# A change to a kernel

A Trainium2 kernel in Tile for eight cores. Each change is traced through the code before it is run; then its result is given, and at the end why.

## The inputs

From the reference program:

~~~python
D_MODEL = 2048
BATCH = 1
SEQ = 512
DEPTH = 1
MIX_WIDTH = D_MODEL
DIFF_WIDTH = MIX_WIDTH // 2
MLA_WIDTH = MIX_WIDTH - DIFF_WIDTH
DH_DIFF = 64
DV_DIFF = 2 * DH_DIFF
H_DIFF = DIFF_WIDTH // DV_DIFF
QK_NOPE = 128
QK_ROPE = 64
QK_HEAD = QK_NOPE + QK_ROPE
V_MLA = 128
H_MLA = MLA_WIDTH // V_MLA
Q_LORA = 512
KV_LORA = 256
ROPE_THETA = 10000.0
D_FF = ((8 * D_MODEL + 3 * 256 - 1) // (3 * 256)) * 256
REL_BUCKETS = 32
REL_MAX_DIST = 128
Q_BLOCK = 128
EPS = 1e-6
Q_DIFF_COLS = H_DIFF * 2 * DH_DIFF
K_DIFF_COLS = H_DIFF * 2 * DH_DIFF
V_DIFF_COLS = H_DIFF * DV_DIFF
IN_COLS = Q_DIFF_COLS + K_DIFF_COLS + V_DIFF_COLS + Q_LORA + KV_LORA + QK_ROPE
kernel_name = "hybrid_diffattn_mla_adaln_encoder"
_drawn_inputs = setup_float32
def setup_float32(seed: int = 0) -> dict:
    key = jax.random.key(0)
    ks = jax.random.split(key, 24)
    f32 = jnp.float32
    L = DEPTH
    def w(k, shape, fan_in, scale=1.0):
        return jax.random.normal(k, shape, f32) * (scale * fan_in ** -0.5)
    def gain(k, shape):
        return 1.0 + 0.02 * jax.random.normal(k, shape, f32)
    return {
        "x": jax.random.normal(ks[0], (BATCH, SEQ, D_MODEL), f32),
        "c": jax.random.normal(ks[1], (BATCH, D_MODEL), f32),
        "rel_bias": 0.5 * jax.random.normal(ks[2], (REL_BUCKETS, H_DIFF), f32),
        "w_ada": w(ks[3], (L, D_MODEL, 6 * D_MODEL), D_MODEL, 0.5),
        "b_ada": 0.1 * jax.random.normal(ks[4], (L, 6 * D_MODEL), f32),
        "g_norm1": gain(ks[5], (L, D_MODEL)),
        "w_in": w(ks[6], (L, D_MODEL, IN_COLS), D_MODEL),
        "g_q_diff": gain(ks[7], (L, DH_DIFF)),
        "g_k_diff": gain(ks[8], (L, DH_DIFF)),
        "lambda_vecs": 0.1 * jax.random.normal(ks[9], (L, 4, DH_DIFF), f32),
        "g_subln": gain(ks[10], (L, DV_DIFF)),
        "g_q_a": gain(ks[11], (L, Q_LORA)),
        "w_q_b": w(ks[12], (L, Q_LORA, H_MLA * QK_HEAD), Q_LORA),
        "g_kv_a": gain(ks[13], (L, KV_LORA)),
        "w_kv_b": w(ks[14], (L, KV_LORA, H_MLA * (QK_NOPE + V_MLA)), KV_LORA),
        "g_q_mla": gain(ks[15], (L, QK_HEAD)),
        "g_k_mla": gain(ks[16], (L, QK_HEAD)),
        "w_out": w(ks[17], (L, MIX_WIDTH, D_MODEL), MIX_WIDTH),
        "g_norm2": gain(ks[18], (L, D_MODEL)),
        "w_gate": w(ks[19], (L, D_MODEL, D_FF), D_MODEL),
        "w_up": w(ks[20], (L, D_MODEL, D_FF), D_MODEL),
        "w_down": w(ks[21], (L, D_FF, D_MODEL), D_FF),
    }
def setup_float32(seed=0):
    import zlib
    import numpy as np
    out = dict(_drawn_inputs(seed))
    spreads = {}
    factors = {'rel_bias': 3.503,
     'g_norm1': 8.0,
     'g_q_diff': 8.0,
     'g_k_diff': 8.0,
     'lambda_vecs': 8.0,
     'g_subln': 24.239,
     'g_q_a': 8.0,
     'w_q_b': 3.462,
     'g_kv_a': 8.0,
     'g_q_mla': 8.0,
     'g_k_mla': 8.0,
     'g_norm2': 8.0}
    for name, (base, spread) in spreads.items():
        noise = np.random.default_rng([zlib.crc32(name.encode()), seed]).standard_normal(out[name].shape)
        drawn = base * np.exp(spread * noise) if base else spread * noise
        out[name] = __import__('jax').numpy.asarray(drawn.astype(out[name].dtype))
    for name, factor in factors.items():
        out[name] = (out[name] * factor).astype(out[name].dtype)
    return out
def setup_inputs():
    return {k: jnp.asarray(v).astype(jnp.bfloat16) for k, v in setup_float32(0).items()}
~~~

## The kernel

This version passes the check below. Parts that the changes do not touch are left out, as marked.

~~~python
import math
import numpy as np
import ml_dtypes
from concourse import mybir
import concourse.bass as bass
from concourse.expressions import smin
AF = mybir.ActivationFunctionType
ALU = mybir.AluOpType
AX = mybir.AxisListType
BF = mybir.dt.bfloat16
F32 = mybir.dt.float32
FH = mybir.dt.float16
G = [list(range(8))]
EPS = 1e-6
S, D, FF = 512, 2048, 5632
FC = FF // 8
BUCKET_STEPS = [1, 2, 3, 4, 5, 6, 7, 8, 12, 16, 23, 32, 46, 64, 91]
SYNC = mybir.DependencyInfo(mybir.DependencyClass.Sync, mybir.DependencyReason.DATA)
def input_shard_spec():
    e8 = ("core_a", "core_b", "hbm")
    return {
        "rel_bias": (None, e8),
# ... lines 23 to 31 left out
def _consts():
    bf = ml_dtypes.bfloat16
    p = np.arange(128)
    ident = np.eye(128)
    blk = (p[:, None] // 64 == p[None, :] // 64).astype(np.float64)
    ones = np.ones((128, 128))
# ... lines 38 to 41 left out
    dup = (p[:, None] % 64 == p[None, :] % 64).astype(np.float64)
    flip = np.eye(128)[::-1]
    cb = np.concatenate([ident, blk, ones, perm, dup, flip], axis=1).astype(bf)
    rel = np.arange(1024) - 511
    buck = sum((np.abs(rel) >= t).astype(np.int64) for t in BUCKET_STEPS) + np.where(rel > 0, 16, 0)
# ... lines 47 to 52 left out
def kernel(tc, ins, outs):
# ... lines 54 to 59 left out
    d_f = nc.dram_tensor("k_f", [1, 1024], BF)
    KB = 1024
# ... lines 62 to 66 left out
    def B(shape, dt, off, name):
        return big.tile(shape, dt, name=name, offset=off)
    def P(shape, dt, name):
        return per.tile(shape, dt, name=name)
    def PS(shape, name, dt=F32):
        return psum.tile(shape, dt, name=name, tag="b")
# ... lines 73 to 83 left out
    cb = P([128, 768], BF, "cb")
    ident, blk, ones, perm, dup, flip = [cb[:, i * 128:(i + 1) * 128] for i in range(6)]
    cs = P([128, 512], F32, "cs")
    identH = P([128, 128], FH, "identH")
# ... lines 88 to 91 left out
    AB = P([128, 2], F32, "AB")
# ... lines 93 to 98 left out
    xTs = per.tile([128, 2, 512], BF, name="xTs", tag="xTs")
    x1T = P([128, 2, 512], FH, "x1T")
    gbc = P([128, 256], F32, "gbc")
    biasg = P([128, 11], F32, "biasg")
    nlam = P([128, 1], F32, "nlam")
    mega = es.enter_context(ExitStack())
    att = mega.enter_context(tc.sbuf_pool(name="att", bufs=1))
    def T(shape, dt, name, tag=None, bufs=None):
        return att.tile(shape, dt, name=name, tag=tag or name, bufs=bufs)
    rot = {}
    def RT(shape, dt, name, base, size, n):
        c = rot.get(name, 0)
        rot[name] = c + 1
        return B(shape, dt, base + size * (c % n), f"{name}_{c}")
    dma_hist = []
    depth = [4]
    def paced(out_, in_):
        d = nc.sync.dma_start(out=out_, in_=in_)
        if len(dma_hist) >= depth[0]:
            tc.add_manual_dep(d.ins, dma_hist[-depth[0]].ins.name, SYNC, reason="pace")
        dma_hist.append(d)
        return d
    def load(out_, in_):
        nc.sync.dma_start(out=out_, in_=in_)
    smalls = []
    ET = mybir.EngineType
    order = es.enter_context(ExitStack())
    order.enter_context(tc.manual_schedule(engines={ET.SP}))
    CE = {ET.PE, ET.Activation, ET.DVE}
    front = ExitStack()
    front.enter_context(tc.manual_schedule(engines=CE))
# ... lines 130 to 137 left out
    pid = nc.sync.partition_id()
    pidv = nc.gpsimd.partition_id()
    mod0 = ins["w_ada"][0]
    win = ins["w_in"][0]
    loff = smin(pid * 128, 704)
    ada = {}
    def load_ada(m, slot, parts=4):
        tl = B([128, 16, 256], BF, ada_off[slot], f"ada{m}")
        ada[m] = tl
        n = 16 // parts
        for h in range(parts):
            if smalls:
                load(*smalls.pop(0))
            paced(tl[:, h * n:(h + 1) * n, :],
                  mod0[h * n * 128:(h + 1) * n * 128, bass.ds(pid * 256 + m * 2048, 256)].rearrange("(t p) c -> p t c", p=128))
    def load_win(tl, base, hs=(0, 4, 8, 12)):
        for h in hs:
            if smalls:
                load(*smalls.pop(0))
            paced(tl[:, h:h + 4, :], win[h * 128:(h + 4) * 128, bass.ds(base, 128)].rearrange("(t p) c -> p t c", p=128))
    wqb = T([128, 4, 192], FH, "wqb")
    wqs = T([128, 4, 128], FH, "wqs")
# ... lines 160 to 164 left out
    for j in range(2):
        load(rowsA[16 + 6 * j:22 + 6 * j, :], bview[:, bass.ds(pid * 256 + j * 128, 128)])
    small_b5 = (b5[:], bview[5:6, bass.ds(pid * 256, 256)])
    load(rowsA[28:30, :], ins["g_norm1"].rearrange("o (a b) -> (o a) b", b=128))
    load(rowsA[30:32, :], ins["g_norm2"].rearrange("o (a b) -> (o a) b", b=128))
# ... lines 170 to 172 left out
    def small(out_, in_):
        smalls.append((out_, in_))
    small(rowsB[0:4, :], ins["g_q_a"].rearrange("o (a b) -> (o a) b", b=128))
    small(rowsB[4:6, :], ins["g_kv_a"].rearrange("o (a b) -> (o a) b", b=128))
    row = lambda n, a, b, r, off=0: small(rowsB[r:r + 1, off:off + b - a], ins[n][:, a:b])
    for base, nm in ((6, "g_q_mla"), (8, "g_k_mla")):
        row(nm, 0, 128, base)
# ... lines 180 to 189 left out
    def rsqrt(dst, src, scale, post=0.0, eps=EPS):
        nc.scalar.activation(dst, src, AF.Ln, scale=scale, bias=eps)
        nc.scalar.activation(dst, dst, AF.Exp, scale=-0.5, bias=post)
    ss = T([128, 4], F32, "ss")
    rs = T([128, 4], F32, "rs")
    def sumsq(eng, t, c0, c1, dst):
        jk = B([128, c1 - c0], BF, 24 * KB + 4 * KB * t + 2 * c0, f"junk{t}_{c0}")
        src = x_sb[:, t, c0:c1]
        if eng == 0:
            nc.scalar.activation(jk[:], src, AF.Square, accum_out=dst)
        else:
            nc.vector.tensor_tensor_reduce(out=jk[:], in0=src, in1=src, scale=1.0, scalar=0.0,
                                           op0=ALU.mult, op1=ALU.add, accum_out=dst)
    cact = T([16, 128], FH, "cact")
    cT = P([128, 16], FH, "cT")
    ce = T([16, 128], F32, "ce")
    nc.scalar.activation(ce[:], rowsA[0:16, :], AF.Exp, scale=-1.0)
    nc.vector.tensor_scalar(out=ce[:], in0=ce[:], scalar1=1.0, scalar2=None, op0=ALU.add)
    nc.vector.reciprocal(ce[:], ce[:])
    nc.vector.tensor_tensor(out=cact[:], in0=rowsA[0:16, :], in1=ce[:], op=ALU.mult)
    nc.vector.tensor_copy(identH[:], ident)
    pc = PS([128, 16], "pc", FH)
    nc.tensor.transpose(pc[:], cact[:], identH[0:16, 0:16])
# ... lines 213 to 216 left out
    def trans(t):
        for h in range(2):
            pt = PS([128, 8, 128], f"pt{t}{h}", BF)
            pts[t, h] = pt
            for k in range(8):
                kk = h * 8 + k
                nc.tensor.transpose(pt[:, k, :], x_sb[:, t, kk * 128:(kk + 1) * 128], ident)
    def ev(t):
        for h in range(2):
            dst = hB[:, h * 8:(h + 1) * 8, t * 128:(t + 1) * 128]
            if h == 0:
                nc.scalar.copy(dst, pts[t, h][:])
            else:
                nc.vector.tensor_copy(dst, pts[t, h][:])
    bcol = lambda m: colA[:, 16 + m:28:6]
    mv_hook, anchor = [], []
    def matvec(m, js=(0, 1), pm=None):
        if pm is None:
            pm = PS([128, 2], f"pm{m}")
        for j in js:
            for k in range(16):
                i_ = nc.tensor.matmul(pm[:, j:j + 1], ada[m][:, k, j * 128:(j + 1) * 128], cT[:, k:k + 1], start=k == 0, stop=k == 15)
                if mv_hook:
                    mv_hook[0](i_)
        return pm
    def modcol(m, dst):
        nc.vector.tensor_tensor(out=dst, in0=matvec(m)[:], in1=bcol(m), op=ALU.add)
    b1g = T([128, 2], F32, "b1g")
    def modscale(m, g, dst):
        nc.vector.scalar_tensor_tensor(out=b1g[:], in0=bcol(m), scalar=1.0, in1=g, op0=ALU.add, op1=ALU.mult)
        pm = matvec(m)
        nc.vector.tensor_tensor(out=dst, in0=pm[:], in1=g, op=ALU.mult)
        nc.vector.tensor_tensor(out=dst, in0=dst, in1=b1g[:], op=ALU.add)
    trans(0)
    ev(0)
    sumsq(0, 0, 0, 2048, ss[:, 0:1])
    trans(1)
    ev(1)
    pa = PS([128, 32], "pa", BF)
    nc.tensor.transpose(pa[:], rowsA[:], ident[0:32, 0:32])
    nc.vector.tensor_copy(colA[:], pa[:])
    pwm = PS([128, 512], "pwm")
    for _ in range(4):
        nc.tensor.matmul(pwm[:], ident, cb[:, 0:512], start=True, stop=True)
    modscale(1, colA[:, 28:30], AB[:, 0:2])
    xA = per.tile([128, 2, 512], F32, name="xA", tag="xA")
    gA = P([128, 2], F32, "gA")
    wmh = []
    def fw(f, k):
        if f == 10:
            return wmh[0][:, k, :]
        i = f // 2
        if i < 2:
            return wgu[f % 2, 0][:, k, i * 128:(i + 1) * 128]
        return wgu[f % 2, 1][:, k, (i - 2) * 128:(i - 1) * 128]
    accs, acch, wcat = {}, {}, {}
    def acc_op(eng, b, n, k):
        ns = slice(0, 2) if n is None else n
        sc, acc, src = B2g[:, k // 2, k % 2:k % 2 + 1], accs[b][:, ns], wcat[b][:, ns, k, :]
        if k == 0:
            eng.tensor_scalar(out=acc, in0=src, scalar1=sc, scalar2=None, op0=ALU.mult)
        else:
            eng.scalar_tensor_tensor(out=acch[b][:, ns] if k == 15 else acc, in0=src, scalar=sc, in1=acc, op0=ALU.mult, op1=ALU.add)
    def ffn_bias(f0, f1):
        pbf = PS([128, 8], "pbf")
        for f in range(f0, f1):
            b, c = (0, f // 2 * 128) if f < 4 else (1, f // 2 * 128 - 256)
            if f == 10:
                for n in range(2):
                    nc.tensor.matmul(pbf[n * 64:(n + 1) * 64, f - f0:f - f0 + 1], acch[b][:, n, c:c + 64], ones[:, 0:1], start=True, stop=True)
            else:
                nc.tensor.matmul(pbf[:, f - f0:f - f0 + 1], acch[b][:, f % 2, c:c + 128], ones[:, 0:1], start=True, stop=True)
        nc.vector.tensor_copy(biasg[:, f0:f1], pbf[:, 0:f1 - f0])
    wgu = {}
    rg = dict(replica_groups=G)
    def fill(n):
        p = PS([128, 512], "fill")
        for _ in range(n):
            nc.tensor.matmul(p[:], ident, cb[:, 0:512], start=True, stop=True)
    with tc.collective(shared_outs=[Ag[:], B1g[:], lat_g[:], at_gd[0][:], at_gd[1][:], at_gm[0][:], at_gm[1][:], B2g[:]], sems=8, **rg) as cc:
        def gather(sem, dst, src, pat="R p f -> S p R f"):
            n = cc.remote_dma_broadcast_einops(dst, src, remote_sem=cc.sems[sem], repeat=pat)
            cc.wait_inc(cc.sems[sem], n, acquire=[dst])
        gather(0, Ag[:], AB[:, 0:2])
        sumsq(1, 1, 0, 2048, ss[:, 1:2])
        trans(2)
        ev(2)
        fill(2)
        trans(3)
        ev(3)
        frow = B([1, 1024], BF, A0 + 74 * KB, "frow")
        tfl = T([128, 896], BF, "tfl")
        for h in range(2):
            pf = PS([1, 512], f"pf{h}")
            nc.tensor.matmul(pf[:], relb[:], oh[:, h * 512:(h + 1) * 512], start=True, stop=True)
            nc.scalar.copy(frow[:, h * 512:(h + 1) * 512], pf[:])
        sumsq(0, 2, 0, 2048, ss[:, 2:3])
        sumsq(0, 3, 0, 2048, ss[:, 3:4])
        rsqrt(rs[:], ss[:], 1.0 / D, eps=epsb[:])
        nc.gpsimd.tensor_copy(xTs[:], hB[:, bass.ds(pidv * 2, 2), :])
        prs_ = PS([128, 512], "prs")
        def rs_row(t):
            dr = T([128, 128], FH, "dr", bufs=4)
            nc.vector.tensor_scalar(out=dr[:], in0=ident, scalar1=rs[:, t:t + 1], scalar2=None, op0=ALU.mult)
            drs.append(dr)
        drs = []
        B1 = T([128, 2], FH, "B1")
        for k in range(16):
            nc.vector.tensor_scalar(out=hT[:, k, :], in0=hB[:, k, :], scalar1=Ag[:, k // 2, k % 2:k % 2 + 1], scalar2=None, op0=ALU.mult)
        for t in range(4):
            rs_row(t)
        def proj(w, p, k0, k1):
            for k in range(k0, k1):
                nc.tensor.matmul(p[:], w[:, k, :], hT[:, k, :], start=k == 0, stop=k == 15)
        pl = PS([128, 512], "pl")
        proj(wl, pl, 0, 16)
        load(d_f[:, :], frow[:])
        load_win(wk, pid * 128 + 1024)
        while smalls:
            load(*smalls.pop(0))
        paced(wkv[:].bitcast(BF), ins["w_kv_b"][0].rearrange("(t p) c -> p t c", p=128))
        paced(wqb[:].bitcast(BF), ins["w_q_b"][0].rearrange("(t p) c -> p t c", p=128))
        load_win(wq, pid * 128)
        paced(*[tfl[:], bass.AP(d_f, 0, [[1, 128], [1, 896]])])
        load(lam_in[:], ins["lambda_vecs"].rearrange("o a b -> o (a b)").to_broadcast([128, 256]))
        paced(cs[:], d_cs[:, :])
        load_win(wv, pid * 128 + 2048)
        load(*small_b5)
        load_ada(3, 2)
        depth[0] = 5
        fill(2)
        pm0 = matvec(0)
        nc.vector.tensor_tensor(out=B1[:], in0=pm0[:], in1=bcol(0), op=ALU.add)
        gather(5, B1g[:], B1[:])
        pk = PS([128, 512], "pk")
        for t in range(4):
            nc.tensor.matmul(prs_[:, t * 128:(t + 1) * 128], ones, drs[t][:], start=True, stop=True)
        proj(wk, pk, 0, 9)
        rsb = T([128, 512], F32, "rsb")
        nc.scalar.copy(rsb[:], prs_[:])
        bsb = T([128, 4], F32, "bsb")
        def unscale(p, name):
            t_ = T([128, 512], F32, "un_" + name, tag="un", bufs=2)
            nc.vector.tensor_tensor(out=t_[:], in0=p[:], in1=rsb[:], op=ALU.mult)
            return t_
        def bias(w, i):
            pb_ = PS([128, 1], f"pb{i}")
            for k in range(16):
                nc.tensor.matmul(pb_[:], w[:, k, :], B1g[:, k // 2, k % 2:k % 2 + 1], start=k == 0, stop=k == 15)
            nc.vector.tensor_copy(bsb[:, i:i + 1], pb_[:])
            return bsb[:, i:i + 1]
        def rstd_act(p, n):
            r = RT([128, 512], F32, "rbc", A0, 2 * KB, 3)
            rsqrt(r[:], p[:], 1.0 / n, eps=epsb[:])
            return r
        def square(p, b, name):
            sq = T([128, 512], BF, "sq_" + name, tag="sq", bufs=3)
            nc.scalar.activation(sq[:], p[:], AF.Square, bias=b)
            return sq
        def stat(sq, m):
            pst = PS([128, 512], "pst")
            nc.tensor.matmul(pst[:], m, sq[:], start=True, stop=True)
            return pst
        tl = unscale(pl, "l")
        bl = bias(wl, 0)
        pb = PS([128, 13], "pb", BF)
        nc.tensor.transpose(pb[:], rowsB[:], ident[0:13, 0:13])
        cpe = T([128, 2], BF, "cpe")
        cdf = T([128, 2], BF, "cdf")
        nc.scalar.copy(colB[:], pb[:])
        nc.scalar.copy(cpe[:], pb[:, 7:10:2])
        nc.scalar.copy(cdf[:], pb[:, 10:12])
        proj(wk, pk, 9, 16)
        pe2 = PS([128, 4], "pe2")
        nc.tensor.matmul(pe2[:, 0:2], perm, cpe[:], start=True, stop=True)
        nc.tensor.matmul(pe2[:, 2:4], dup, cdf[:], start=True, stop=True)
        bk = bias(wk, 1)
        lat = T([128, 512], FH, "lat")
        nc.scalar.activation(lat[:], tl[:], AF.Identity, bias=bl)
        gather(1, lat_g[:], lat[:])
        tk = unscale(pk, "k")
        sqk_ = square(tk, bk, "k")
        nc.vector.tensor_copy(colB[:, 7:10:2], pe2[:, 0:2])
        nc.vector.tensor_copy(colB[:, 10:12], pe2[:, 2:4])
# ... lines 401 to 416 left out
        def lam():
            for n in range(2):
                lj = T([128, 64], F32, "lj", bufs=2)
                nc.vector.tensor_tensor_reduce(out=lj[:], in0=lam_in[:, n * 128:n * 128 + 64], in1=lam_in[:, n * 128 + 64:n * 128 + 128],
                                               scale=1.0, scalar=0.0, op0=ALU.mult, op1=ALU.add, accum_out=ls[:, n:n + 1])
            nc.scalar.activation(ls[:], ls[:], AF.Exp)
        def lam2():
            nc.vector.tensor_tensor(out=nlam[:], in0=ls[:, 1:2], in1=ls[:, 0:1], op=ALU.subtract)
            nc.vector.tensor_scalar(out=nlam[:], in0=nlam[:], scalar1=0.2, scalar2=None, op0=ALU.subtract)
        rk_ = rstd_act(stat(sqk_, blk), 64)
        kT = T([128, 512], FH, "kT")
        nc.vector.scalar_tensor_tensor(out=kT[:], in0=tk[:], scalar=bk, in1=rk_[:], op0=ALU.add, op1=ALU.mult)
        proj(wq, pq, 6, 16)
        tq = unscale(pq, "q")
        bq = bias(wq, 2)
        sqq_ = square(tq, bq, "q")
        nc.vector.tensor_scalar(out=kT[:], in0=kT[:], scalar1=gqk[:], scalar2=None, op0=ALU.mult)
        sqv = B([128, 2, 512], BF, A0 + 10 * KB, "sqv")
        nc.vector.tensor_tensor(out=sqv[:], in0=lat_g[:, 4:6, :], in1=lat_g[:, 4:6, :], op=ALU.mult)
        load_ada(4, 1)
        load_ada(2, 0)
        wo = B([128, 16, 256], BF, 72 * KB, "wo")
        for h in range(0, 16, 4):
            paced(wo[:, h:h + 4, :], ins["w_out"][0, h * 128:(h + 4) * 128, :].rearrange("(t p) c -> p t c", p=128))
        gu_loads = []
        for b, (c0, c1) in enumerate(((0, 256), (256, 704))):
            wcat[b] = B([128, 2, 16, c1 - c0], BF, [24, 40][b] * KB, f"w{b}")
        for b, (c0, c1) in enumerate(((0, 256), (256, 704))):
            for n, nm in enumerate(("w_gate", "w_up")):
                w_ = wcat[b][:, n]
                wgu[n, b] = w_
                st = 4 - 2 * b
                for h in range(0, 16, st):
                    a_ = (w_[:, h:h + st, :], ins[nm][0, h * 128:(h + st) * 128, c0:c1].rearrange("(t p) c -> p t c", p=128))
                    if b == 0:
                        paced(*a_)
                    else:
                        gu_loads.append(a_)
        gu_loads = [gu_loads[i // 2 + 8 * (i % 2)] for i in range(16)]
        def gated(n, after):
            for _ in range(n):
                d = paced(*gu_loads.pop(0))
                tc.add_manual_dep(d.ins, after.ins.name, SYNC, reason="pace")
        sqc = B([128, 4, 512], BF, A0 + 6 * KB, "sqc")
        kn = B([128, 512], FH, A0 + 34 * KB, "kn")
        kr = B([128, 512], FH, A0 + 35 * KB, "kr")
        qn = B([128, 512], FH, A0 + 32 * KB, "qn")
        qpr = T([128, 512], FH, "qpr", tag="lat", bufs=1)
        qp = B([128, 512], FH, A0 + 33 * KB, "qp")
        knT = B([128, 512], FH, A0 + 72 * KB, "knT")
        kpT = B([128, 512], FH, A0 + 73 * KB, "kpT")
        vm = B([128, 4, 128], BF, A0 + 75 * KB, "vm")
        sqn = B([128, 512], BF, A0 + 12 * KB, "sqn")
        sqp = B([128, 512], BF, A0 + 13 * KB, "sqp")
        sqk = B([128, 512], BF, A0 + 14 * KB, "sqk")
        sqkp = B([128, 512], BF, A0 + 15 * KB, "sqkp")
        qT = T([128, 512], FH, "qT")
        vd = T([128, 4, 128], BF, "vd")
        brow = T([1, 128], FH, "brow")
        onesr = T([1, 128], BF, "onesr")
        nc.gpsimd.memset(onesr[:], 1.0)
        u1 = T([128, 4], F32, "u1")
        rq = T([128, 4], F32, "rq")
        rvp = T([128, 4], F32, "rvp")
        def probs():
            c = rot.get("pr", 0)
            rot["pr"] = c + 1
            c %= 9
            return B([128, 512], BF, A0 + (36 + c) * KB if c < 5 else (68 + c - 5) * KB, f"pr{rot['pr']}")
        dst_ = {}
        def dlog(i):
            dlog_mm(i)
            dlog_sm(i)
        def dlog_mm(i):
            pls = []
            for c in range(2):
                pl_ = PS([128, 512], "plg")
                r0 = c * 64
                nc.tensor.matmul(pl_[:], qT[r0:r0 + 64, i * 128:(i + 1) * 128], kT[r0:r0 + 64, :], start=True, stop=True)
                pls.append(pl_)
            dst_[i] = pls
        def dlog_sm(i, between=None):
            sm = T([128, 2], F32, "smd", bufs=3)
            pls, prs = dst_[i], []
            for c in range(2):
                nm = T([128, 1], F32, "nm", bufs=4)
                o0 = 384 - 128 * i
                nc.vector.tensor_tensor_reduce(out=pls[c][:], in0=pls[c][:], in1=tb[:, o0:o0 + 512], scale=1.0, scalar=3.0e38,
                                               op0=ALU.add, op1=ALU.min, accum_out=nm[:])
                pr = probs()
                nc.scalar.activation(pr[:], pls[c][:], AF.Exp, scale=-1.0, bias=nm[:], accum_out=sm[:, c:c + 1])
                prs.append(pr)
                if c == 0 and between:
                    between()
            dst_[i] = (prs, sm)
        def ddiag(i):
            prs, sm = dst_[i]
            rc = T([128, 2], F32, "rcd", bufs=3)
            nc.vector.reciprocal(rc[:], sm[:])
            dgs = [T([128, 128], BF, "dg", bufs=10) for _ in range(2)]
            (nc.vector if i else nc.gpsimd).tensor_scalar(out=dgs[0][:], in0=ident, scalar1=rc[:, 0:1], scalar2=None, op0=ALU.mult)
            nc.gpsimd.tensor_scalar(out=dgs[1][:], in0=ident, scalar1=rc[:, 1:2], scalar2=nlam[:], op0=ALU.mult, op1=ALU.mult)
            dst_[i] = list(zip(prs, dgs))
        class Att:
            def __init__(self, i, parts, po, v, eng, pre=False):
                self.i, self.parts, self.po, self.v, self.eng, self.pre = i, parts, po, v, eng, pre
            def t(self):
                self.pT = PS([128, 4, 128], "pT")
                parts = self.parts()
                for kt in range(4):
                    for n, (pr, dg) in enumerate(parts):
                        nc.tensor.matmul(self.pT[:, kt, :], pr[:, kt * 128:(kt + 1) * 128], dg[:],
                                         start=n == 0, stop=n == len(parts) - 1)
            def cp(self):
                n_ = rot.get("aT", 0)
                rot["aT"] = n_ + 1
                if n_ % 4 < 3:
                    self.aT = B([128, 4, 128], BF, A0 + (41 + n_ % 4) * KB, f"aT{n_}")
                else:
                    self.aT = T([128, 4, 128], BF, "aTx")
                if self.eng:
                    nc.scalar.copy(self.aT[:], self.pT[:])
                else:
                    nc.vector.tensor_copy(self.aT[:], self.pT[:])
            def pv(self):
                po = self.po()
                c0 = self.i * 128 % po.shape[-1]
                if self.pre:
                    nc.tensor.matmul(po[:, c0:c0 + 128], brow[:], onesr[:], start=True, stop=False)
                for kt in range(4):
                    nc.tensor.matmul(po[:, c0:c0 + 128], self.v[:, kt, :], self.aT[:, kt, :], start=kt == 0 and not self.pre, stop=kt == 3)
        sm_ = {}
        class Mlog:
            def __init__(self, i):
                self.i = i
            def mm(self):
                sl = slice(self.i * 128, (self.i + 1) * 128)
                self.pl = PS([128, 512], "plg")
                nc.tensor.matmul(self.pl[:], qn[:, sl], knT[:], start=True, stop=False)
                nc.tensor.matmul(self.pl[:], qp[:, sl], kpT[:], start=False, stop=True)
            def red(self):
                self.nm = T([128, 1], F32, "nm", bufs=4)
                nc.vector.tensor_reduce(out=self.nm[:], in_=self.pl[:], axis=AX.X, op=ALU.max, negate=True)
            def mul(self):
                nc.vector.tensor_tensor(out=self.nm[:], in0=self.nm[:], in1=rq[:, self.i:self.i + 1], op=ALU.mult)
            def ex(self):
                pr = probs()
                sm = T([128, 1], F32, "smm", bufs=4)
                nc.scalar.activation(pr[:], self.pl[:], AF.Exp, scale=rq[:, self.i:self.i + 1], bias=self.nm[:], accum_out=sm[:])
                sm_[self.i] = (pr, sm)
        def mdiag(i):
            pr, sm = sm_[i]
            rc = T([128, 1], F32, "rcm", bufs=2)
            nc.vector.reciprocal(rc[:], sm[:])
            dg = T([128, 128], BF, "dg", bufs=10)
            nc.vector.tensor_scalar(out=dg[:], in0=ident, scalar1=rc[:], scalar2=None, op0=ALU.mult)
            sm_[i] = [(pr, dg)]
        nc.gpsimd.tensor_tensor(out=sqkp[64:128, :], in0=lat_g[64:128, 6, :], in1=lat_g[64:128, 6, :], op=ALU.mult)
        nc.gpsimd.tensor_tensor(out=sqc[:], in0=lat_g[:, 0:4, :], in1=lat_g[:, 0:4, :], op=ALU.mult)
        pkp = PS([128, 512], "pkp")
        nc.tensor.matmul(pkp[:], perm, lat_g[:, 6, :], start=True, stop=True)
        pzk = PS([128, 512], "pzk")
        for k in range(2):
            nc.tensor.matmul(pzk[:], wkv[:, k, 0:128], lat_g[:, 4 + k, :], start=k == 0, stop=k == 1)
        pz = [PS([128, 512], "pzn"), PS([128, 512], "pzp")]
        for k in range(2):
            nc.tensor.matmul(pz[0][:], wqb[:, k, 0:128], lat_g[:, k, :], start=k == 0, stop=False)
        lam()
        nc.vector.scalar_tensor_tensor(out=kr[:], in0=pkp[:], scalar=colB[:, 9:10], in1=cs[:], op0=ALU.mult, op1=ALU.mult)
        psq = stat(sqq_, blk)
        rq_ = rstd_act(psq, 64)
        tb = T([128, 896], BF, "tb")
        for h in range(2):
            pf = PS([128, 448], f"pg{h}")
            nc.tensor.matmul(pf[:], flip, tfl[:, h * 448:(h + 1) * 448], start=True, stop=True)
            nc.scalar.copy(tb[:, h * 448:(h + 1) * 448], pf[:])
        pst2 = PS([128, 512], "pst")
        for k in range(2):
            nc.tensor.matmul(pst2[:], ones, sqv[:, k, :], start=k == 0, stop=k == 1)
        for k in range(2, 4):
            nc.tensor.matmul(pz[0][:], wqb[:, k, 0:128], lat_g[:, k, :], start=False, stop=k == 3)
        nc.vector.scalar_tensor_tensor(out=qT[:], in0=tq[:], scalar=bq, in1=rq_[:], op0=ALU.add, op1=ALU.mult)
        lam2()
        r1 = rstd_act(pst2, 256)
        for k in range(4):
            nc.tensor.matmul(pz[1][:], wqs[:, k, :], lat_g[:, k, :], start=k == 0, stop=k == 3)
        dlog_mm(0)
        dlog_sm(0)
        bv = bias(wv, 3)
        nc.scalar.mul(qn[:], pz[0][:], 2.0 ** -6)
        nc.gpsimd.tensor_tensor(out=sqn[:], in0=qn[:], in1=qn[:], op=ALU.mult)
        pv = PS([128, 4, 128], "pv")
        def vch(i, a=0, b=16):
            for k in range(a, b):
                nc.tensor.matmul(pv[:, i, :], hT[:, k, i * 128:(i + 1) * 128], wv[:, k, :], start=k == 0, stop=k == 15)
        vch(0)
        nc.scalar.mul(qpr[:], pz[1][:], 2.0 ** -6.5)
        nc.vector.tensor_tensor(out=kn[:], in0=pzk[:], in1=r1[:], op=ALU.mult)
        nc.vector.tensor_tensor(out=sqk[:], in0=kn[:], in1=kn[:], op=ALU.mult)
        dlog_mm(1)
        nc.gpsimd.tensor_tensor(out=qp[:], in0=qpr[:], in1=cs[:], op=ALU.mult)
        nc.gpsimd.tensor_tensor(out=sqp[:], in0=qpr[:], in1=qpr[:], op=ALU.mult)
        ddiag(0)
        pkd = PS([128, 512], "pkd")
        nc.tensor.matmul(pkd[:], dup, kr[:], start=True, stop=True)
        vch(1, 0, 4)
        pst3 = PS([128, 512], "pst")
        nc.tensor.matmul(pst3[:], ones, sqk[:], start=True, stop=False)
        nc.tensor.matmul(pst3[:], ones[64:128, :], sqkp[64:128, :], start=False, stop=True)
        dlog_mm(2)
        vch(1, 4, 16)
        rks = []
        dlog_sm(1, lambda: rks.append(rstd_act(pst3, 192)))
        rk = rks[0]
        bvc = T([128, 1], FH, "bvc")
        nc.vector.scalar_tensor_tensor(out=bvc[:], in0=nlam[:], scalar=1.0, in1=bv, op0=ALU.add, op1=ALU.mult)
        vch(2, 0, 8)
        dlog_sm(2)
        vch(2, 8, 16)
        nc.vector.scalar_tensor_tensor(out=knT[:], in0=kn[:], scalar=colB[:, 8:9], in1=rk[:], op0=ALU.mult, op1=ALU.mult)
        nc.vector.scalar_tensor_tensor(out=kpT[:], in0=pkd[:], scalar=colB[:, 7:8], in1=rk[:], op0=ALU.mult, op1=ALU.mult)
        dlog_mm(3)
        dlog_sm(3)
        vch(3)
        ddiag(1)
        po, pom = [], []
        da = [Att(i, lambda i=i: dst_[i], lambda i=i: po[i // 2], vd, i != 2, True) for i in range(4)]
        ma = [Att(i, lambda i=i: sm_[i], lambda i=i: pom[i // 2], vm, i in (0, 3)) for i in range(4)]
        ml = [Mlog(i) for i in range(4)]
        pbr = PS([1, 128], "pbr")
        nc.tensor.matmul(pbr[:], bvc[:], identH[:], start=True, stop=True)
        da[0].t()
        ml[0].mm()
        pss = PS([128, 4, 4], "pss")
        o1 = ones[:, 0:1]
        for i in range(4):
            sl = slice(i * 128, (i + 1) * 128)
            nc.tensor.matmul(pss[:, 0, i:i + 1], sqn[:, sl], o1, start=True, stop=False)
            nc.tensor.matmul(pss[:, 0, i:i + 1], sqp[:, sl], o1, start=False, stop=True)
            for k in range(4):
                nc.tensor.matmul(pss[:, 1, i:i + 1], sqc[:, k, sl], o1, start=k == 0, stop=k == 3)
            for k in range(2):
                nc.tensor.matmul(pss[:, 2, i:i + 1], sqv[:, k, sl], o1, start=k == 0, stop=k == 1)
        ml[0].red()
        nc.vector.tensor_scalar(out=u1[:], in0=pss[:, 1, :], scalar1=192.0 * EPS / 512.0 / 4096.0, scalar2=192.0 * EPS * EPS / 4096.0, op0=ALU.mult, op1=ALU.add)
        nc.vector.tensor_tensor(out=u1[:], in0=pss[:, 0, :], in1=u1[:], op=ALU.add)
        nc.vector.tensor_copy(brow[:], pbr[:])
        ddiag(2)
# ... lines 665 to 692 left out
        def half_a(h):
            hs = slice(h * 256, (h + 1) * 256)
            nc.scalar.activation(sqo[:, hs], po[h][:], AF.Square)
        def half_b(h):
            hs = slice(h * 256, (h + 1) * 256)
            pso = PS([128, 256], f"pso{h}")
            nc.tensor.matmul(pso[:], ones, sqo[:, hs], start=True, stop=True)
            rsqrt(ro[:, hs], pso[:], 1.0 / 128, eps=epsb[:])
        def half_c(h):
            hs = slice(h * 256, (h + 1) * 256)
            nc.vector.scalar_tensor_tensor(out=od[:, hs], in0=po[h][:], scalar=csub[:], in1=ro[:, hs], op0=ALU.mult, op1=ALU.mult)
            gather((2, 7)[h], at_gd[h][:], od[:, hs])
# ... lines 705 to 710 left out
        da[2].pv()
        nc.vector.tensor_tensor(out=B2[:], in0=pm3[:], in1=bcol(3), op=ALU.add)
        gather(4, B2g[:], B2[:])
        half_c(0)
# ... lines 715 to 741 left out
        def wout(j, sh, half):
            for h in range(8):
                src = (at_gm if half else at_gd)[sh][:, h, :]
                nc.tensor.matmul(pw[j][sh][:], wo[:, 8 * half + h, j * 128:(j + 1) * 128], src, start=half == 0 and h == 0, stop=half == 1 and h == 7)
        ma[0].pv()
        wout(0, 0, 0)
        ma[1].pv()
        nc.scalar.copy(om[:, 0:256], pom[0][:])
        gather(3, at_gm[0][:], om[:, 0:256])
        ma[3].t()
        ma[3].cp()
        accs[0] = B([128, 2, 256], F32, 2 * KB, "acc0")
        for k in range(6):
            acc_op(nc.vector, 0, None, k)
        nc.vector.scalar_tensor_tensor(out=b1g[:], in0=bcol(4), scalar=1.0, in1=colA[:, 30:32], op0=ALU.add, op1=ALU.mult)
        pom.append(PS([128, 256], "pom1"))
        ma[2].pv()
        matvec(2, (1,), pm2)
        ma[3].pv()
        omi = nc.scalar.copy(om[:, 256:512], pom[1][:])
        gather(6, at_gm[1][:], om[:, 256:512])
        gated(3, omi)
        nc.vector.tensor_tensor(out=A2[:], in0=pm4[:], in1=colA[:, 30:32], op=ALU.mult)
        nc.vector.tensor_tensor(out=A2[:], in0=A2[:], in1=b1g[:], op=ALU.add)
        nc.vector.tensor_tensor(out=gt1[:], in0=pm2[:], in1=bcol(2), op=ALU.add)
        nc.vector.tensor_tensor(out=gA[:], in0=gt1[:], in1=A2[:], op=ALU.mult)
        for j in range(2):
# ... lines 769 to 773 left out
    def gt2_acc(k0, k1):
        for k in range(k0, k1):
            if k == 0:
                gacc.append(B([128, 256], F32, 24 * KB, "gacc"))
                gacc.append(B([128, 256], FH, 25 * KB, "gacch"))
                nc.vector.tensor_scalar(out=gacc[0][:], in0=ada[5][:, k, :], scalar1=cTF[:, k:k + 1], scalar2=None, op0=ALU.mult)
                nc.vector.tensor_tensor(out=gacc[0][0:1, :], in0=gacc[0][0:1, :], in1=b5[:], op=ALU.add)
            else:
                nc.vector.scalar_tensor_tensor(out=gacc[k == 15][:], in0=ada[5][:, k, :], scalar=cTF[:, k:k + 1], in1=gacc[0][:],
                                               op0=ALU.mult, op1=ALU.add)
    gacc = []
    def gt2_bc():
        pgb = PS([128, 256], "pgb")
        nc.tensor.matmul(pgb[:], ones, gacc[1][:], start=True, stop=True)
        nc.scalar.copy(gbc[:], pgb[:])
    mega.close()
    wdp = es.enter_context(tc.sbuf_pool(name="wdp", bufs=1, reuse_waits="tile"))
    wd = wdp.tile([128, 8, 5, 256], BF, name="wd")
    wdm = wdp.tile([128, 8, 256], BF, name="wdm")
# ... lines 793 to 797 left out
    FO = dict(gt=(0, 2, 2), sil=(4, 2, 2), R2=(8, 2, 1), ut=(10, 2, 2), actl=(14, 1, 5), u=(0, 0.5, 4),
              st=(4, 1, 1), actm=(72, 1, 1), xr=(19, 4, 1), o1=(77, 1, 2), ob=(79, 0.5, 2))
    def F(shape, dt, name, tag=None, bufs=None):
        o, n, b = FO[tag or name]
        return RT(shape, dt, tag or name, int(o * KB), int(n * KB), b)
    with tc.collective(shared_outs=[t[:] for t in act_g + [actm_g] + u_g + out_g + [st_g]], sems=15, **rg) as cc:
        def gather(sem, dst, src, pat="R p f -> S p R f"):
            n = cc.remote_dma_broadcast_einops(dst, src, remote_sem=cc.sems[sem], repeat=pat)
            cc.wait_inc(cc.sems[sem], n, acquire=[dst])
        x2 = [P([128, 512], BF, f"sq1_{j}") for j in range(2)]
        for h in range(2):
            hs = slice(h * 256, (h + 1) * 256)
            for j in range(2):
                u = F([128, 256], BF, "u", bufs=4)
                ui = nc.vector.scalar_tensor_tensor(out=u[:], in0=pw[j][h][:], scalar=gA[:, j:j + 1], in1=xA[:, j, hs], op0=ALU.mult, op1=ALU.add)
                gather((0, 1, 13, 14)[2 * h + j], u_g[j][:, h], u[:])
                u_last = ui
            for j in range(2):
                nc.vector.scalar_tensor_tensor(out=x1T[:, j, hs], in0=pw[j][h][:], scalar=gt1[:, j:j + 1], in1=xTs[:, j, hs],
                                               op0=ALU.mult, op1=ALU.add)
                nc.scalar.activation(x2[j][:, hs], x1T[:, j, hs], AF.Square)
        acch[0] = B([128, 2, 256], FH, 23 * KB, "acch0")
# ... lines 820 to 823 left out
        def make_r2():
            p = PS([128, 512], "pr2")
            nc.tensor.matmul(p[:], ones[0:8, :], st_g[:], start=True, stop=True)
            rsqrt(R2[:], p[:], 1.0 / D, eps=epsb[:])
        actl = [F([128, 512], BF, f"actl{j}", tag="actl") for j in range(5)]
        actm = F([128, 256], BF, "actm")
        def mm(p, f, j):
            for r in range(8):
                nc.tensor.matmul(p[:].rearrange("p (h s) -> p h s", h=2), fw(f, 2 * r + j), u_g[j][:, :, r, :],
                                 start=(r == 0 and j == 0), stop=(r == 7 and j == 1))
        def mmh(p, f, j, h):
            for r in range(8):
                nc.tensor.matmul(p[:, h * 256:(h + 1) * 256], fw(f, 2 * r + j), u_g[j][:, h, r, :],
                                 start=(r == 0 and j == 0), stop=(r == 7 and j == 1))
        def evac(pg, pu, i):
            gt = F([128, 512], F32, "gt", bufs=2)
            sl_ = F([128, 512], F32, "sil", bufs=2)
            ut = F([128, 512], F32, "ut", bufs=2)
            nc.vector.tensor_tensor(out=gt[:], in0=pg[:], in1=R2[:], op=ALU.mult)
            nc.scalar.activation(sl_[:], gt[:], AF.Silu, bias=biasg[:, 2 * i:2 * i + 1])
            nc.vector.tensor_tensor(out=ut[:], in0=pu[:], in1=R2[:], op=ALU.mult)
            nc.vector.scalar_tensor_tensor(out=actl[i][:], in0=ut[:], scalar=biasg[:, 2 * i + 1:2 * i + 2], in1=sl_[:],
                                           op0=ALU.add, op1=ALU.mult)
            gather(3 + i, act_g[i][:], actl[i][:])
        xr = F([128, 4, 256], F32, "xr")
        def xrow(t):
            px = PS([128, 256], f"pxr{t}", FH)
            for j in range(2):
                nc.tensor.transpose(px[:, j * 128:(j + 1) * 128], x1T[:, j, t * 128:(t + 1) * 128], identH[:])
            nc.scalar.copy(xr[:, t, :], px[:])
        xrow(0)
        xrow(1)
        pf_ = {f: PS([128, 512], f"pf{f}") for f in range(4)}
        for f in range(4):
            mmh(pf_[f], f, 0, 0)
# ... lines 859 to 867 left out
        accs[1] = per.tile([128, 2, 512], F32, name="acc1", tag="xA")[:, :, 0:448]
        acch[1] = per.tile([128, 2, 512], FH, name="acch1", tag="xTs")[:, :, 0:448]
# ... lines 870 to 875 left out
        for r in range(8):
            paced(wd[:, r, :, :], wdr[r, 0:640, :].rearrange("(j p) c -> p j c", p=128))
        for h in range(2):
            paced(wdm[h * 64:(h + 1) * 64, :, :], wdr[:, 640:704, :].rearrange("r p c -> p r c"))
        for d in dma_hist[n0:n0 + 3]:
            tc.add_manual_dep(d.ins, trig.ins.name, SYNC, reason="pace")
# ... lines 882 to 900 left out
        for i in range(2, 5):
            ps_ = [PS([128, 512], f"pf{2 * i}"), PS([128, 512], f"pf{2 * i + 1}")]
            for j in range(2):
                mm(ps_[0], 2 * i, j)
# ... lines 905 to 919 left out
        nc.scalar.activation(sl_[64:128, :], gt[0:64, :], AF.Silu, bias=biasg[0:64, 10:11])
        tiles = lambda t_: t_[64:128, :].rearrange("p (a b s) -> p b a s", a=2, b=2)
        for h in range(2):
            nc.vector.scalar_tensor_tensor(out=actm[h * 64:(h + 1) * 64, :].rearrange("p (a s) -> p a s", a=2), in0=tiles(gt)[:, h],
                                           scalar=biasg[64:128, 10:11], in1=tiles(sl_)[:, h], op0=ALU.add, op1=ALU.mult)
        gather(8, actm_g[:], actm[:])
        units = ((0, 0, 256), (1, 0, 256), (2, 0, 128), (2, 128, 256), (3, 0, 128), (3, 128, 192), (3, 192, 256))
# ... lines 927 to 929 left out
        def down(n, js, first, last):
            t, a_, b_ = units[n]
            for j in js:
                for r in range(8):
                    nc.tensor.matmul(pd[n][:], act_g[j][:, r, t * 128:(t + 1) * 128], wd[:, r, j, a_:b_] if n < 6 else wdl[:, r, j, :],
                                     start=first and j == js[0] and r == 0, stop=last and j == js[-1] and r == 7)
        def down_mixed(ns, first):
            for r in range(8):
                for n in ns:
                    t, a_, b_ = units[n]
                    hp, a = slice(t % 2 * 64, t % 2 * 64 + 64), t // 2
                    nc.tensor.matmul(pd[n][:], actm_g[hp, r, a * 128:(a + 1) * 128], wdm[hp, r, a_:b_] if n < 6 else wdml[hp, r, :],
                                     start=first and r == 0, stop=False)
        def fin(n):
            t, a_, b_ = units[n]
            c_ = slice(a_, b_)
            if n == 6:
                nc.vector.tensor_tensor(out=obs[t][:, c_], in0=pd[n][:], in1=xr[:, t, c_], op=ALU.add)
            else:
                nc.vector.tensor_tensor(out=o1s[t][:, c_], in0=pd[n][:], in1=gbc[:, c_], op=ALU.mult)
                nc.vector.tensor_tensor(out=obs[t][:, c_], in0=o1s[t][:, c_], in1=xr[:, t, c_], op=ALU.add)
            return cc.remote_dma_broadcast_einops(out_g[t][:, :, c_], obs[t][:, c_], remote_sem=cc.sems[9 + t], repeat="R p f -> S p R f")
        obs, o1s = [], []
        down(0, range(4), True, False)
        down(1, range(4), True, False)
        gt2_bc()
        down_mixed((0, 1), False)
        gl = gbc[:, 192:256].unsqueeze(1).to_broadcast([128, 8, 64])
        nc.vector.tensor_tensor(out=wdml[:], in0=wdm[:, :, 192:256], in1=gl, op=ALU.mult)
        for t in range(4):
            o1s.append(F([128, 256], F32, "o1", bufs=2))
            obs.append(F([128, 256], BF, "ob", bufs=2))
            if t == 2:
                down_mixed((2, 3, 4, 5, 6), True)
            ns = [n for n in range(7) if units[n][0] == t]
            for n in ns:
                down(n, (4,) if t < 2 else range(5), False, True)
                inc = fin(n)
            cc.wait_inc(cc.sems[9 + t], len(ns) * inc, acquire=[out_g[t][:]])
# ... lines 969 to 976 left out
~~~

## The check

Each version is built for the chip and then run in the instruction-level simulator with its race detector on. The run must end, and the outputs must be finite and agree with the reference within bounds. A version can fail by a data race, a semaphore race, a deadlock, NaN or inf, wrong values, a read of memory that it has not written, or a refusal by the build. The simulator fills memory that was never written with NaN and refuses most reads of bytes that still belong to an earlier tile. Tile gives a tile its slot at its first write; tiles of one tag take their slots in the order in which the code first writes them, while other ready work may be reordered; a deadlock over slots is found when the kernel is built.

## Change 1, to the kernel above

~~~diff
--- before.py
+++ after.py
@@ -305,7 +305,7 @@
         trans(3)
         ev(3)
         frow = B([1, 1024], BF, A0 + 74 * KB, "frow")
-        tfl = T([128, 896], BF, "tfl")
+        tb = T([128, 896], BF, "tb")
         for h in range(2):
             pf = PS([1, 512], f"pf{h}")
             nc.tensor.matmul(pf[:], relb[:], oh[:, h * 512:(h + 1) * 512], start=True, stop=True)
@@ -337,7 +337,7 @@
         paced(wkv[:].bitcast(BF), ins["w_kv_b"][0].rearrange("(t p) c -> p t c", p=128))
         paced(wqb[:].bitcast(BF), ins["w_q_b"][0].rearrange("(t p) c -> p t c", p=128))
         load_win(wq, pid * 128)
-        paced(*[tfl[:], bass.AP(d_f, 0, [[1, 128], [1, 896]])])
+        paced(tb[:], bass.AP(d_f, 0, [[1, 128], [1, 896]]))
         load(lam_in[:], ins["lambda_vecs"].rearrange("o a b -> o (a b)").to_broadcast([128, 256]))
         paced(cs[:], d_cs[:, :])
         load_win(wv, pid * 128 + 2048)
@@ -492,7 +492,7 @@
             for c in range(2):
                 pl_ = PS([128, 512], "plg")
                 r0 = c * 64
-                nc.tensor.matmul(pl_[:], qT[r0:r0 + 64, i * 128:(i + 1) * 128], kT[r0:r0 + 64, :], start=True, stop=True)
+                nc.tensor.matmul(pl_[:], qT[r0:r0 + 64, i * 128:(i + 1) * 128][:, ::-1], kT[r0:r0 + 64, :], start=True, stop=True)
                 pls.append(pl_)
             dst_[i] = pls
         def dlog_sm(i, between=None):
@@ -514,8 +514,8 @@
             rc = T([128, 2], F32, "rcd", bufs=3)
             nc.vector.reciprocal(rc[:], sm[:])
             dgs = [T([128, 128], BF, "dg", bufs=10) for _ in range(2)]
-            (nc.vector if i else nc.gpsimd).tensor_scalar(out=dgs[0][:], in0=ident, scalar1=rc[:, 0:1], scalar2=None, op0=ALU.mult)
-            nc.gpsimd.tensor_scalar(out=dgs[1][:], in0=ident, scalar1=rc[:, 1:2], scalar2=nlam[:], op0=ALU.mult, op1=ALU.mult)
+            (nc.vector if i else nc.gpsimd).tensor_scalar(out=dgs[0][:], in0=flip, scalar1=rc[:, 0:1], scalar2=None, op0=ALU.mult)
+            nc.gpsimd.tensor_scalar(out=dgs[1][:], in0=flip, scalar1=rc[:, 1:2], scalar2=nlam[:], op0=ALU.mult, op1=ALU.mult)
             dst_[i] = list(zip(prs, dgs))
         class Att:
             def __init__(self, i, parts, po, v, eng, pre=False):
@@ -585,11 +585,6 @@
         nc.vector.scalar_tensor_tensor(out=kr[:], in0=pkp[:], scalar=colB[:, 9:10], in1=cs[:], op0=ALU.mult, op1=ALU.mult)
         psq = stat(sqq_, blk)
         rq_ = rstd_act(psq, 64)
-        tb = T([128, 896], BF, "tb")
-        for h in range(2):
-            pf = PS([128, 448], f"pg{h}")
-            nc.tensor.matmul(pf[:], flip, tfl[:, h * 448:(h + 1) * 448], start=True, stop=True)
-            nc.scalar.copy(tb[:, h * 448:(h + 1) * 448], pf[:])
         pst2 = PS([128, 512], "pst")
         for k in range(2):
             nc.tensor.matmul(pst2[:], ones, sqv[:, k, :], start=k == 0, stop=k == 1)
~~~

### Trace

**Step 1. The hunks in order.**
- H1: `tfl = T([128, 896], BF, "tfl")` becomes `tb = T([128, 896], BF, "tb")`. The shape and dtype stay; the pool is `att` and the tag changes.
- H2: the overlapping-window DMA from `d_f` now writes `tb`. `paced(*[...])` becomes a plain call with the same two arguments.
- H3: the stationary operand of the differential logits becomes `qT[r0:r0 + 64, i * 128:(i + 1) * 128][:, ::-1]`.
- H4: both diagonals in `ddiag` are scaled from `flip` (`cb[:, 640:768]`) instead of `ident`.
- H5: the later `tb` tile, PSUM tiles `pg0` and `pg1` (tag "b"), two matmuls with `flip`, and two ScalarE copies are removed.

**Step 2. H1, name and space.** Who writes `tb` before its first read, and under that name? The readers are in `dlog_sm`: `in1=tb[:, o0:o0 + 512]`. That closure looks up `tb` when called, first at `dlog_sm(0)`. The name is bound far earlier, and H5 removes the only other visible binding, so no later unwritten tile shadows it. Two `att` tags of 1792 bytes per partition become one, so space falls. No printed line still names `tfl`; lines 401 to 416 and 665 to 692 are left out and cannot be checked for it.

**Step 3. H2, the DMA and its order.** `load(d_f[:, :], frow[:])` still stands first, then the read through `bass.AP(d_f, 0, [[1, 128], [1, 896]])`. The Trainium skill's DMA page says that issue on one queue does not order a read after an earlier write, so a completion wait is needed. Does the change remove one? The source, its access pattern, the earlier writer and the queue are all unaltered; the dependence on `d_f` goes by the DRAM tensor that both calls name, and Tile produces the semaphores. Only the destination tile differs.

Bounds: partition p, column c reads `f[p + c]`, at most 127 + 895 = 1022, inside 1024. The destination is a tracked tile, so the VectorE read waits for the DMA's completion, as the PE read of `tfl` did. Nothing is left of the race suspicion here.

**Step 4. H2 with H3, the bias rows.** What did the old `tb` hold? The matmul gives `flip.T @ tfl`, and `flip` is symmetric, so old `tb[p, c] = f[127 - p + c]`. New `tb[p, c] = f[p + c]`. The old value passed through PSUM F32 and back to BF, a permutation of bf16 values, so no rounding difference arises.

For block i, `o0 = 384 - 128 * i`.
- i = 0: `o0` = 384. Old row q, key s reads index 127 - q + 384 + s = 511 - q + s, which is rel = s - q offset by 511, matching `rel = np.arange(1024) - 511`.
- New row p, with the stationary columns reversed, holds query q = 127 - p. It reads p + 384 + s = 511 - q + s, the same index.
- i = 1: `o0` = 256; p + 256 + s = 511 - (128 + q) + s.
- i = 3: `o0` = 0; p + s = 511 - (384 + q) + s, and columns 0 to 511 are inside 896.

The bias agrees for every block.

**Step 5. H3, the operand's legality.** Can the PE take a stationary operand with step -1? The first slice is [64, 128] and the second reverses its free dimension: step -1 element, count 128, starting at column 128i + 127. Dim 0 still steps one row, and partitions start at 0 or 64 as before. The Trainium skill's TensorE page lists, for fast weight load, a column step from -1,023 to 1,024 elements with 128 columns and a non-fp32 dtype; step -1 with FH lies inside that. The lowest address read is column 128i, so no byte outside the block is touched. Whether the builder's slicing takes `::-1` is not shown by a printed line; a slice with a step appears already in `colB[:, 7:10:2]`, but only positive. This remains the one open point. Both c = 0 and c = 1 pass through the same line, so both maps are reversed alike.

**Step 6. The softmax on reversed rows.** `nm`, `pr` and `sm[:, c:c + 1]` are all per partition of `pls[c]`, so partition p consistently belongs to query 127 - p. The VectorE operation takes one PSUM tensor and one SBUF tensor, as before, with equal partition starts.

**Step 7. H4, the order restored.** `Att.t` computes `pT[key, q] = sum over p of pr[p, key] * dg[p, q]`. With `dg[p, q] = flip[p, q] * rc[p]`, only p = 127 - q contributes, giving `pr[127 - q, key] * rc[127 - q]`, which is query q normalised by its own sum. Samples: q = 0 takes row 127; q = 64 takes row 63; q = 127 takes row 0.

The second diagonal also multiplies by `nlam[:]` per partition. Is `nlam` the same on all partitions? `lam_in` is loaded with `.to_broadcast([128, 256])`, and `lam` reduces along the free dimension, so every partition holds one value and the reversal does not matter. The two maps accumulate into `pT` with both flipped.

`aT` and `po` are then in the original query order. `mdiag` still uses `ident`, and `Mlog.mm` still takes unreversed `qn`, so the other head agrees with itself. Tag "dg" is shared by both, but each tile is written whole before use. `flip` is in `cb` in SBUF, legal for GpSimd and VectorE.

**Step 8. H5, PSUM slots and waits.** Removed waits: PE on the `tfl` DMA, ScalarE on `pg0`/`pg1`, DVE on the ScalarE copies. The DVE now waits on the DMA directly. Are neighbours still ordered? `psq`, `rstd_act(psq, 64)` and `pst2` use their own tiles and dependencies.

Could two fewer tag-"b" tiles cause a slot deadlock? A tile after the removal, such as `pst2`, now needs two fewer slots to have been released before it, so its claim waits on the same or an older tile. If the slots rotate, its predecessor moves two places older; if a free pool serves them, two fewer claims are outstanding. No new slot wait appears. A same-bank collision between two engines is covered by Tile's tracking of each tile's accesses.

Can the new DVE wait close a cycle? The `tb` DMA sits on SP before `load(lam_in...)`, which feeds `lam()`, and `lam()` already precedes `dlog_sm(0)` on DVE. SP thus already had to pass the `tb` DMA for DVE to reach that point; its pacing predecessors are earlier weight loads. No cycle.

**Step 9. Weighing.** Bias index, softmax row, diagonal and output order form one consistent reversal, undone once in `Att.t`. The riskiest new access is the step -1 stationary read of `qT`; its values are closed by `in0=flip` in `ddiag`, and its step lies in the documented range. The remaining doubt is builder acceptance of a negative slice, which would show as a refusal. The forecast is that the version will pass.

Verdict before the run: it passes the check (chance of passing: 83 in 100).

### Result

The version was refused by the build.

~~~text
AssertionError: matmul: the stationary operand (lhsT) lowers to [[512, 64], [-1, 128]], whose free dimension has a negative step; the compiler back end reads the stationary operand back to front, so lhsT cannot be reversed (the compiler back end: "RHS AP cannot have negative stride")
~~~

## Trying a fix

The message refuses the stationary operand of a matmul: `[[512, 64], [-1, 128]]` is 64 partitions of a 512-column row, then 128 columns with step -1. That is `qT[r0:r0 + 64, i * 128:(i + 1) * 128][:, ::-1]` in `dlog_mm`, which the change introduced; no other printed operand is reversed. The slice itself lowers; it is `lhsT` that must not be reversed. The repair must still put query 127 - p of block i on output partition p, because `tb` and `flip` expect it, while `lhsT` steps forward. Reversing all 512 columns where VectorE writes `qT` stores query 511 - j in column j. Block i then starts at column (3 - i) * 128, whose column p holds query 128i + 127 - p. One write serves all eight matmuls, and the direct window load stays.

~~~diff
--- before.py
+++ after.py
@@ -493,5 +493,5 @@
                 pl_ = PS([128, 512], "plg")
                 r0 = c * 64
-                nc.tensor.matmul(pl_[:], qT[r0:r0 + 64, i * 128:(i + 1) * 128][:, ::-1], kT[r0:r0 + 64, :], start=True, stop=True)
+                nc.tensor.matmul(pl_[:], qT[r0:r0 + 64, (3 - i) * 128:(4 - i) * 128], kT[r0:r0 + 64, :], start=True, stop=True)
                 pls.append(pl_)
             dst_[i] = pls
@@ -591,5 +591,5 @@
         for k in range(2, 4):
             nc.tensor.matmul(pz[0][:], wqb[:, k, 0:128], lat_g[:, k, :], start=False, stop=k == 3)
-        nc.vector.scalar_tensor_tensor(out=qT[:], in0=tq[:], scalar=bq, in1=rq_[:], op0=ALU.add, op1=ALU.mult)
+        nc.vector.scalar_tensor_tensor(out=qT[:], in0=tq[:][:, ::-1], scalar=bq, in1=rq_[:][:, ::-1], op0=ALU.add, op1=ALU.mult)
         lam2()
         r1 = rstd_act(pst2, 256)
~~~

Every stationary slice of `qT` now has step 1, and both inputs of its VectorE write are reversed alike, so each query meets its own factor from `rq_`; `bq` is one value per partition. No tile, wait or space total is added. The risks are a refusal of a negative step on a VectorE input, a left-out reader of `qT`, and a fault that the refusal hid. The Trainium skill's VectorE page allows a step of -1, so a pass is likely. Chance of passing: 82 in 100.

The patched version passed the check.

The run confirms that the reversed VectorE inputs build and give right values; the patched version was not run on a chip. The patch cures the fault and adds no wait, and it keeps the change's direct window load and removed matmuls. The forecast's "allows a step of -1" is too strong: the Trainium skill's VectorE page gives that step as a condition of a mode for 16-bit data, while `tq` and `rq_` are F32.

## Why change 1 failed

The deciding rule comes from the message: the build admits no negative free step on the stationary operand of a plain matmul such as this one, with no `perf_mode`. The Trainium skill's TensorE page gives a range of column steps that includes negative ones, but as the condition under which fast weight load engages, not as a rule of legality. Before the change this matmul took `qT` forwards, and the rows of `tb` were reversed instead by a matmul whose stationary operand `flip` is itself read forwards.

On a chip. The build refuses this version, so no program exists and nothing reaches a chip.

The trace in hindsight. Step 5 went wrong. It raised the right question, "Can the PE take a stationary operand with step -1?", and answered that "step -1 with FH lies inside that", taking the fast-weight-load range as a rule of legality. It noted that the precedent it cited, `colB[:, 7:10:2]`, has a positive step, yet left only slicing as "the one open point", and step 9 called the step "in the documented range". The slicing was accepted; the operand's role in the matmul was the obstacle. The printed code shows no other stationary operand with a negative step. That should have lowered the confidence, although the refusal itself follows only from knowing the builder's rule.

The arithmetic of steps 4, 6 and 7 holds, and the patched version relies on it.

To carry over. When a change reverses the stationary operand of a plain matmul (no `perf_mode`) with a negative free step, expect the build to refuse it; a reversal made by the VectorE instruction that produces the tile was accepted here. A range quoted as the condition for a fast mode does not show that the operand is legal.
